# A change to a kernel

A Trainium2 kernel in Tile. Each change is traced through the code before it is run; then its result is given, and at the end why.

## The inputs

From the reference program:

~~~python
D_MODEL = 1024
BATCH = 1
SEQ = 2048
DEPTH = 1
DEC_BATCH = 8
DEC_SEQ = 8
PAST_LEN = 16384
PAGE_SIZE = 128
H_A = 8
DK_A = 128
DV_A = 128
QK_A = H_A * DK_A
D_A = H_A * DV_A
CHUNK = 64
D_B = 1024
CONV_W = 31
PLE_DIM = 256
EPS = 1e-6
SPLIT_SIZES = (QK_A, QK_A, D_A, D_A, D_B, D_B, D_B, D_MODEL, D_MODEL)
N_IN = sum(SPLIT_SIZES)
SPLIT_POINTS = tuple(int(v) for v in np.cumsum(SPLIT_SIZES)[:-1])
kernel_name = "hybrid_hgrn2_conformer_step"
_first_inputs = setup_inputs
_narrow_inputs = setup_inputs
~~~

The reference program's inputs, by name, type and shape:

~~~text
x_prompt: float32 [1, 2048, 1024]
x_sample: float32 [8, 8, 1024]
state_hgrn: float32 [1, 8, 8, 128, 128]
state_conv: float32 [1, 8, 30, 1024]
p_prompt: float32 [1, 1, 2048, 256]
p_sample: float32 [1, 8, 8, 256]
lb_param: float32 [1, 1024]
norm_mix: float32 [1, 1024]
w_in: float32 [1, 1024, 9216]
b_in: float32 [1, 9216]
gnorm_a: float32 [1, 1024]
w_br_a: float32 [1, 1024, 1024]
conv_w: float32 [1, 31, 1024]
conv_b: float32 [1, 1024]
ln_g: float32 [1, 1024]
ln_b: float32 [1, 1024]
w_br_b: float32 [1, 1024, 1024]
w_o: float32 [1, 1024, 1024]
w_ple: float32 [1, 256, 1024]
w_ple_gate: float32 [1, 1024, 1024]
norm_ple: float32 [1, 1024]
norm_final: float32 [1024]
~~~

## The kernel

This version passes the check below. Parts that the changes do not touch are left out, as marked.

~~~python
import bisect
from contextlib import ExitStack
import concourse.bass as bass
import concourse.tile as tile
from concourse import mybir
from concourse._compat import with_exitstack
from concourse.masks import make_identity
F32 = mybir.dt.float32
F32R = mybir.dt.float32r
I32 = mybir.dt.int32
AF = mybir.ActivationFunctionType
ALU = mybir.AluOpType
PSUM = bass.MemoryType.PSUM
DRAM = bass.MemoryType.DRAM
P = 128
KB = 8
D = 1024
NH = 8
SEQ = 2048
NS = 64
T = SEQ + NS
HALF = 1024
G = 512
CW = 31
EPS = 1e-6
TAP_RATIO = 1.6
RAW_LAG = 1
KTS = 7.7
SIN = 1.0
LVT = ((2.0, (1, 2)), (4.25, (4, 8, 16)), (5.4, (32, 64)))
XS = 48
VEC_AT = 6
FILL_PRIO = 0
LNT = (-0.4, 2, 2.6, 4, 5, 8, 8.1, 9.6, 9.1, 10.5)
# ... lines 35 to 37 left out
LAST_W = 0.3
# ... lines 39 to 42 left out
XON = 4.0
EDGE_W = -0.6
EDGE0 = -2.5
EDGE1 = 3.0
START = [(0, 0, "norm", 2), (0, 0, "norm", 3), (0, 3, "turn", 2), (0, 4, "norm", 4), (0, 5, "turn", 3), (0, 7, "norm", 5),
         (1, 3, "turn", 4), (1, 3, "norm", 6), (2, 0, "turn", 5), (2, 1, "norm", 7), (2, 5, "turn", 6), (3, 1, "turn", 7)]
NV = 4
PAIR = 8
WGN = 8
WG0 = 0.4
WG1 = 0.32
WGL = 1.6
MORE = 2
SUMB = 4
SQB = 4
DGB = 1
WO0 = 0.8
WO1 = 0.7
WOL = 3.4
VEC_U = 0
MASK_U = 2
XOUT0 = 24
XOUT_STEP = 10
XIN0 = 7
XIN1 = 12
GATE_BUFS = 4
UNIT_OF = {"q": 0, "f": 1, "v": 2, "za": 3, "ga": 4, "gb": 5, "zb": 6, "ma": 7, "mb": 8}
def view(t, off, dims):
    return bass.AP(t.tensor, t.offset + off, [list(t.ap[0])] + [list(d) for d in dims])
def f32(ap):
    return ap.bitcast(F32)
@with_exitstack
def tile_hybrid_step(
# ... lines 76 to 81 left out
):
# ... lines 83 to 87 left out
    dram = ctx.enter_context(tc.tile_pool(name="dram", bufs=1, space=DRAM))
    g_dr = dram.tile([D, T], F32, name="g_dr")
    cv_dr = dram.tile([D, T], F32, name="cv_dr")
    zb_dr = dram.tile([D, T], F32, name="zb_dr")
    ma_dr = dram.tile([D, T], F32, name="ma_dr")
    am_dr = dram.tile([D, 2, T], F32, name="am_dr")
    xt_dr = dram.tile([D, HALF + NS], F32, name="xt_dr")
    mg_dr = dram.tile([D, T], F32, name="mg_dr")
    const = ctx.enter_context(tc.tile_pool(name="const", bufs=1))
    xres = ctx.enter_context(tc.tile_pool(name="xres", bufs=1))
    st12 = ExitStack()
    wp = st12.enter_context(tc.tile_pool(name="wp", bufs=3, side="right"))
    stg = st12.enter_context(tc.tile_pool(name="stg", bufs=5, side="right"))
    ps_mm = st12.enter_context(tc.tile_pool(name="ps_mm", bufs=3, space=PSUM))
    st1 = ExitStack()
    c1 = st1.enter_context(tc.tile_pool(name="c1", bufs=1))
    h2 = st1.enter_context(tc.tile_pool(name="h2", bufs=2))
    h1 = st1.enter_context(tc.tile_pool(name="h1", bufs=1))
    xp = st1.enter_context(tc.tile_pool(name="xp", bufs=3))
    sm = st1.enter_context(tc.tile_pool(name="sm", bufs=4))
    ps_1 = st1.enter_context(tc.tile_pool(name="ps_1", bufs=1, space=PSUM))
    nmix = c1.tile([P, D], F32, name="nmix")
    ident = const.tile([P, P], F32, name="ident")
    make_identity(nc, ident)
    mhalf = const.tile([P, 1], F32, name="mhalf")
    nc.vector.memset(mhalf, -0.5)
    lead = const.tile([P, 16], F32, name="lead")
    nc.vector.memset(lead, 0.0)
    X = {}
    def x_alloc(slot, cap=None, second=False):
        cap = cap or (512, 576)[slot]
        if slot == 0:
            X[slot] = tuple(xres.tile([P, KB, cap], F32R, tag=f"x0{e}", name=f"x0{e}") for e in "hl")
        else:
            X[slot] = tuple(
                view(xres.tile([P, KB * 576 + 64], F32R, tag=f"x1{e}", name=f"x1{e}"),
                     XS * second, [[cap, KB], [1, cap]]) for e in "hl")
    xt = {}
    def x_load(b):
        n = P if b < 16 else NS
        t = xp.tile([P, D], F32, tag="xt", name="xt", bufs=4)
        xt[b] = t
        src = x_prompt[0, b * P:(b + 1) * P, :] if b < 16 else x_s2
        nc.sync.dma_start(out=t[0:n], in_=src)
    def x_norm(b):
        n = P if b < 16 else NS
        t = xt[b]
        ss = sm.tile([P, 2], F32, tag="xss", name="xss")
        for e in range(2):
            junk = h1.tile([P, G], F32, tag="kt", name="junk")
            nc.scalar.activation(out=junk[0:n], in_=t[0:n, e * G:(e + 1) * G], func=AF.Square, accum_out=ss[0:n, e:e + 1])
        rs = sm.tile([P, 1], F32, tag="xrs", name="xrs")
# ... lines 140 to 145 left out
    def x_turn(b, e, tags):
        xh, xl = X[b // 4 % 2]
        pt = ps_1.tile([P, 4, P], F32, tag=tags[turns[0] % len(tags)], name="xtr")
        turns[0] += 1
        for i in range(4):
            k = 4 * e + i
            nc.tensor.transpose(pt[:, i, :], xt[b][:, P * k:P * (k + 1)], ident)
        c = slice(P * (b % 4), P * (b % 4 + 1))
        h, l = xh[:, 4 * e:4 * e + 4, c], xl[:, 4 * e:4 * e + 4, c]
        nc.scalar.activation(out=h, in_=pt, func=AF.Copy)
        nc.vector.tensor_tensor(out=l, in0=pt, in1=f32(h), op=ALU.subtract)
    xo = {}
    def x_turn_out(b, e):
        n = P if b < 16 else NS
        if e == 0:
            xo[b] = xp.tile([P, KB, P], F32, tag="xt", name="xo", bufs=4)
        pt = ps_mm.tile([P, 4, P], F32, tag="mm", name="xtr")
        for i in range(4):
            k = 4 * e + i
            nc.tensor.transpose(pt[:, i, 0:n], xt[b][0:n, P * k:P * (k + 1)], ident[0:n, 0:n])
        nc.scalar.activation(out=xo[b][:, 4 * e:4 * e + 4, 0:n], in_=pt[:, :, 0:n], func=AF.Copy)
        if e:
            t0 = P * b - HALF
            nc.scalar.dma_start(out=xt_dr[:, t0:t0 + n].rearrange("(k p) t -> p k t", p=P), in_=xo[b][:, :, 0:n])
    def x_in(slot, e):
        if e == 0:
            x_alloc(slot, second=True)
        t0, n = ((0, 512), (512, 576))[slot]
        nc.sync.dma_start(
            out=f32(X[slot][1][:, 4 * e:4 * e + 4, 0:n]),
            in_=xt_dr[G * e:G * (e + 1), t0:t0 + n].rearrange("(k p) t -> p k t", p=P))
    def x_split(slot, k):
        h, l = X[slot][0][:, k, :], X[slot][1][:, k, :]
        nc.scalar.activation(out=h, in_=f32(l), func=AF.Copy)
        nc.vector.tensor_tensor(out=l, in0=f32(l), in1=f32(h), op=ALU.subtract)
# ... lines 181 to 183 left out
    raw0 = wp.tile([P, KB, P], F32, tag="raw", name="raw", bufs=2)
    nc.sync.dma_start(out=raw0, in_=w_in[0][:, D:D + P].rearrange("(k p) c -> p k c", p=P))
    x_load(2)
    x_load(3)
    every = ("tr", "ab", "kv", "o")
    x_alloc(0)
    x_alloc(1)
    vrow = h1.tile([P, P], F32, tag="sg", name="vrow")
    def load_vec(i):
        if i == 0:
            nc.gpsimd.dma_start(out=vrow[0:72], in_=b_in[0].rearrange("(r c) -> r c", c=P))
        elif i == 7:
            nc.gpsimd.dma_start(out=cw_r, in_=conv_w[0])
        else:
            vec = (gnorm_a, conv_b, ln_g, ln_b, norm_ple, lb_param)[i - 1]
            nc.gpsimd.dma_start(out=vrow[64 + 8 * i:72 + 8 * i], in_=vec[0].rearrange("(r c) -> r c", c=P))
    cw_r = view(h2.tile([P, 2, 576], F32, tag="kq", name="cw_r"), 0, [[1, D]])[0:CW]
    for i in range(NV):
        load_vec(i)
    vcol = const.tile([P, P], F32, name="vcol")
    onest = const.tile([P, P], F32, name="onest")
    lbv = c1.tile([P, NH], F32, name="lbv")
    oml = c1.tile([P, NH], F32, name="oml")
    lmx = c1.tile([P, NH], F32, name="lmx")
    cw = c1.tile([P, KB, 32], F32, name="cw")
    dmask = c1.tile([P, 32], F32, name="dmask")
    smask = c1.tile([NS, 8], F32, name="smask")
    lmask = {h: c1.tile([P, 16], I32, name=f"lmask{h}") for h in (1, 2, 4, 8, 16)}
    def bias(kind, j):
        c = UNIT_OF[kind] * 8 + j
        return vcol[:, c:c + 1]
    def vc(i, j):
        c = 72 + 8 * i + j
        return vcol[:, c:c + 1]
    GNA, CB, LNG, LNB, NPLE, LBP = range(6)
    def set_vectors():
        tr = ps_1.tile([P, G], F32, tag="tr", name="tr")
        nc.tensor.transpose(tr[:, 0:120], vrow[0:120], ident[0:120, 0:120])
        for j in range(KB):
            nc.tensor.transpose(tr[:, 128 + 32 * j:128 + 32 * j + CW], cw_r[:, P * j:P * (j + 1)], ident[0:CW, 0:CW])
        nc.vector.tensor_copy(vcol[:, 0:120], tr[:, 0:120])
        nc.vector.tensor_copy(
# ... lines 226 to 235 left out
    def set_masks():
        nc.vector.memset(onest, 1.0 / D)
        nc.vector.tensor_reduce(
            out=dmask, in_=ident.rearrange("p (a t) -> p t a", t=32), axis=mybir.AxisListType.X, op=ALU.add)
        for h, m in lmask.items():
            nb = 16 // h
            red = c1.tile([P, 16], F32, name="red", tag="red", bufs=2)
            nc.vector.tensor_reduce(
                out=red[:, 0:nb], in_=dmask.rearrange("p (b e i) -> p b e i", e=2, i=h)[:, :, 0, :],
                axis=mybir.AxisListType.X, op=ALU.add)
            nc.vector.tensor_copy(
                m.rearrange("p (b i) -> p b i", i=h), red[:, 0:nb].unsqueeze(2).broadcast_to([P, nb, h]))
        nc.vector.tensor_reduce(
            out=smask, in_=ident[0:NS, 0:NS].rearrange("p (b i) -> p b i", i=8), axis=mybir.AxisListType.X, op=ALU.add)
    lvl = [c1.tile([P, 2, 576], F32, name=f"lvl{i}") for i in range(3)]
    at = c1.tile([P, 4, P], F32, name="at")
    at_s = c1.tile([NS, NS], F32, name="at_s")
    qm = c1.tile([P, 8, NS], F32, name="qm")
    s_all = c1.tile([P, NH, P], F32, name="s_all")
    tails = c1.tile([P, NH, 30], F32, name="tails")
    d32p = ps_1.tile([P, 5, 96], F32, name="d32p")
    nc.vector.memset(d32p, 0.0)
    for t in (lvl[0], lvl[1], lvl[2], at, at_s, qm, tails):
# ... lines 259 to 262 left out
        def __init__(self, n, block, xs, c0, evac, extra=0.0):
            self.n, self.block, self.xs, self.c0, self.evac = n, block, xs, c0, evac
            self.pre, self.mid, self.post, self.loads = [], {}, [], None
            self.i = len(units)
            units.append(self)
            clock.append(clock[-1] + n / 512.0 + extra)
    blocks = []
    class Block:
        def __init__(self, src):
            self.src = src
            self.i = len(blocks)
            self.raw = self.hi = self.lo = None
            blocks.append(self)
    def load_raw(b):
        b.raw = wp.tile([P, KB, P], F32, tag="raw", name="raw", bufs=2)
        nc.sync.dma_start(out=b.raw, in_=b.src.rearrange("(k p) c -> p k c", p=P))
    def split_w(b):
        b.hi = wp.tile([P, KB, P], F32R, tag="whi", name="whi")
        b.lo = wp.tile([P, KB, P], F32R, tag="wlo", name="wlo")
        nc.scalar.activation(out=b.hi, in_=b.raw, func=AF.Copy)
        nc.vector.tensor_tensor(out=b.lo, in0=b.raw, in1=f32(b.hi), op=ALU.subtract)
        b.raw = None
# ... lines 285 to 287 left out
    def store(out, in_, lag=0):
        if lag:
            pend.append((now[0] + lag, out, in_))
        else:
            nc.scalar.dma_start(out=out, in_=in_)
    def flush(i):
        keep = [e for e in pend if e[0] > i]
        for e in pend:
            if e[0] <= i:
                nc.scalar.dma_start(out=e[1], in_=e[2])
        pend[:] = keep
    def at_time(t, fn, prio=2):
        todo.append((t, prio, len(todo), fn))
    s_state = {}
    def lvl_row(h):
        i = (h.bit_length() - 1) % 6
        return lvl[i // 2][:, i % 2, :]
    class Hgrn:
        def __init__(self, j, tok0, smp):
            self.j, self.tok0, self.smp = j, tok0, smp
            self.n = 576 if smp else 512
            self.m = 5 if smp else 4
            self.kq = self.rp = self.v = self.za = None
        def alloc_kq(self):
            if self.kq is None:
                self.kq = h2.tile([P, 2, 576], F32, tag="kq", name="kq")
                self.rp = h2.tile([P, 2, 576], F32, tag="rp", name="rp")
                nc.gpsimd.memset(self.rp[:, 0, 0:self.n], 1.0)
        def evac_f(self, ps, o, n):
            self.alloc_kq()
            nc.scalar.activation(out=self.rp[:, 1, o:o + n], in_=ps[:, 0:n], func=AF.Sigmoid, bias=bias("f", self.j))
        def evac_q(self, ps, o, n):
            nc.scalar.activation(out=self.kq[:, 1, o:o + n], in_=ps[:, 0:n], func=AF.Silu, bias=bias("q", self.j))
        def evac_v(self, ps, o, n):
            if o == 0:
                self.vt = h1.tile([P, 576], F32, tag="vt", name="vt")
            nc.scalar.activation(out=self.vt[:, o:o + n], in_=ps[:, 0:n], func=AF.Identity, bias=bias("v", self.j))
        def evac_za(self, ps, o, n):
            if o == 0:
                self.za = h2.tile([P, 576], F32, tag="za", name="za")
            nc.scalar.activation(out=self.za[:, o:o + n], in_=ps[:, 0:n], func=AF.Silu, bias=bias("za", self.j))
        def v_turn(self):
            self.v = h2.tile([P, 4, P], F32, tag="v", name="v")
            pt = ps_1.tile([P, G], F32, tag="tr", name="vtr")
            for c in range(4):
                nc.tensor.transpose(pt[:, P * c:P * (c + 1)], self.vt[:, P * c:P * (c + 1)], ident)
            nc.scalar.activation(out=self.v, in_=pt.rearrange("p (c d) -> p c d", c=4), func=AF.Copy)
        def v_turn_sample(self):
            self.vs = h1.tile([NS, P], F32, tag="vs", name="vs")
            pt = ps_1.tile([P, G], F32, tag="tr", name="vtr")
            nc.tensor.transpose(pt[0:NS, 0:P], self.vt[:, 512:576], ident)
            nc.scalar.activation(out=self.vs, in_=pt[0:NS, 0:P], func=AF.Copy)
            self.s0 = xp.tile([P, 8, P], F32, tag="xt", name="s0", bufs=4)
            nc.sync.dma_start(out=self.s0, in_=state_hgrn[0, :, self.j].rearrange("b k v -> k b v"))
            self.vm = xp.tile([NS, 8, P], F32, tag="xt", name="vm", bufs=4)
            nc.gpsimd.tensor_tensor(
                out=self.vm, in0=self.vs.unsqueeze(1).broadcast_to([NS, 8, P]),
                in1=smask.unsqueeze(2).broadcast_to([NS, 8, P]), op=ALU.mult)
        def prep(self):
            n, j = self.n, self.j
            f = self.rp[:, 1, 0:n]
            nc.vector.tensor_scalar(
                out=f, in0=f, scalar1=oml[:, j:j + 1], scalar2=lbv[:, j:j + 1], op0=ALU.mult, op1=ALU.add)
            nc.scalar.activation(out=self.kq[:, 0, 0:n], in_=f, func=AF.Identity, scale=-1.0, bias=1.0)
            nc.vector.tensor_scalar(out=f, in0=f, scalar1=1e-30, scalar2=None, op0=ALU.max)
        def grow(self, h):
            n = self.n if h <= 4 else 512
            nb = n // (2 * h)
            io = view(self.rp, 0, [[576 + h, 2], [2 * h, nb], [1, h]])
            tt = view(self.rp, 576 + 2 * h - 1, [[-h, 2], [2 * h, nb], [0, h]])
            nc.vector.tensor_tensor(out=io, in0=io, in1=tt, op=ALU.mult)
        def decay(self, h):
            n = self.n if h <= 4 else 512
            nb = n // (2 * h)
            lv = lvl_row(h)
            if h == 1:
                o = view(lv, 1, [[2, n // 2]])
                a, b = (view(t, 577, [[2, n // 2]]) for t in (self.kq, self.rp))
            else:
                o = view(lv, 0, [[h, 2], [2 * h, nb], [1, h]])
                a, b = (view(t, 0, [[576 + h, 2], [2 * h, nb], [1, h]]) for t in (self.kq, self.rp))
            nc.vector.tensor_tensor(out=o, in0=a, in1=b, op=ALU.mult)
        def chunks(self, h):
            for c in range(4):
                yield c, 4
            if self.smp and h <= 4:
                yield 4, 2
        def mm_diag(self):
            for c, nq in self.chunks(0):
                for b in range(nq):
                    o = P * c + 32 * b
                    nc.tensor.matmul(
                        d32p[32 * b:32 * b + 32, c, 0:32], lhsT=self.kq[:, 0, o:o + 32], rhs=self.kq[:, 1, o:o + 32],
                        start=True, stop=True)
        def mm_level(self, h):
            lv = lvl_row(h)
            kk = self.kq[:, 0, :] if h == 1 else lv
            if h == 16:
                self.ab = ps_1.tile([P, 4, P], F32, tag="ab", name="ab")
# ... lines 387 to 402 left out
        def evac_diag(self):
            m = self.m
            self.d32 = h1.tile([P, 5, 32], F32, tag="d32", name="d32")
            nc.vector.tensor_tensor(
                out=self.d32[:, 0:m], in0=d32p[:, 0:m, 0:32], in1=dmask.unsqueeze(1).broadcast_to([P, m, 32]),
                op=ALU.mult)
        def evac_level(self, h):
            m = 4 if h > 4 else self.m
            nb = 16 // h
            src = (view(self.ab, 0, [[P, 4], [16, 1], [1, 16]]) if h == 16 else
                   view(d32p, 16 + 16 * h.bit_length(), [[96, m], [h, nb], [1, h]]))
            nc.vector.copy_predicated(
                view(self.d32, h, [[32, m], [2 * h, nb], [1, h]]),
                view(lmask[h], 0, [[0, m], [h, nb], [1, h]]),
                src)
        def gather(self):
            for b in range(4):
                r = slice(32 * b, 32 * b + 32)
                nc.scalar.activation(out=at[r, :, r], in_=self.d32[r, 0:4, :], func=AF.Copy)
            for b in range(2):
                nc.scalar.activation(
                    out=at[64 * b:64 * b + 32, :, 64 * b + 32:64 * b + 64],
                    in_=self.ab[64 * b:64 * b + 32, :, 64 * b + 32:64 * b + 64], func=AF.Copy)
            nc.scalar.activation(out=at[0:64, :, 64:P], in_=self.ab[0:64, :, 64:P], func=AF.Copy)
            if self.smp:
                for b in range(2):
                    r = slice(32 * b, 32 * b + 32)
                    nc.scalar.activation(out=at_s[r, r], in_=self.d32[r, 4, :], func=AF.Copy)
        def final(self):
            n = self.n
            nc.vector.tensor_tensor(
                out=self.kq[:, :, 0:n], in0=self.kq[:, :, 0:n], in1=self.rp[:, :, 0:n], op=ALU.mult)
            if self.smp:
                nc.vector.tensor_copy(
                    view(qm, 0, [[72, 8], [1, 8]]), self.kq[:, 1, 512:576].rearrange("p (b i) -> p b i", i=8))
        def k_turn(self):
            self.kt = h1.tile([P, 4, P], F32, tag="kt", name="kt")
            pt = ps_1.tile([P, G], F32, tag="tr", name="ktr")
            for c in range(4):
                nc.tensor.transpose(pt[:, P * c:P * (c + 1)], self.kq[:, 0, P * c:P * (c + 1)], ident)
            nc.scalar.activation(out=self.kt, in_=pt.rearrange("p (c d) -> p c d", c=4), func=AF.Copy)
        def k_turn_sample(self):
            self.kts = h1.tile([NS, P], F32, tag="kts", name="kts")
            pt = ps_1.tile([P, G], F32, tag="tr", name="ktr")
            nc.tensor.transpose(pt[0:NS, 0:P], self.kq[:, 0, 512:576], ident)
            nc.scalar.activation(out=self.kts, in_=pt[0:NS, 0:P], func=AF.Copy)
        def mm_kv(self):
            self.kv = ps_1.tile([P, 4, P], F32, tag="kv", name="kv")
            for c in range(4):
                nc.tensor.matmul(self.kv[:, c, :], lhsT=self.kt[:, c, :], rhs=self.v[:, c, :], start=True, stop=True)
        def chain(self):
            j = self.j
            prev = s_state.get(j)
            st = h2.tile([P, 4, P], F32, tag="st", name="st")
            self.s = [prev]
            for c in range(4):
# ... lines 459 to 461 left out
                if prev is None:
                    nc.vector.tensor_copy(out, self.kv[:, c, :])
                else:
                    nc.vector.scalar_tensor_tensor(
                        out=out, in0=prev, scalar=self.rp[:, 1, P * c + P - 1:P * c + P], in1=self.kv[:, c, :],
                        op0=ALU.mult, op1=ALU.add)
                prev = out
# ... lines 469 to 472 left out
        def mm_o(self):
            self.o = ps_1.tile([P, 4, P], F32, tag="o", name="o")
            for c in range(4):
                last = self.s[c] is None
                nc.tensor.matmul(self.o[:, c, :], lhsT=at[:, c, :], rhs=self.v[:, c, :], start=True, stop=last)
                if not last:
                    nc.tensor.matmul(
                        self.o[:, c, :], lhsT=self.kq[:, 1, P * c:P * (c + 1)], rhs=self.s[c], start=False, stop=True)
        def norm(self, o, n, m):
            ss = sm.tile([P, 4], F32, tag="oss", name="oss")
            on = h1.tile([P, 4, P], F32, tag="on", name="on")
            for c in range(m):
                nc.scalar.activation(out=on[0:n, c, :], in_=o[0:n, c, :], func=AF.Square, accum_out=ss[0:n, c:c + 1])
            rs = sm.tile([P, 4], F32, tag="ors", name="ors")
# ... lines 487 to 490 left out
            for c in range(m):
                nc.scalar.activation(out=on[0:n, c, :], in_=o[0:n, c, :], func=AF.Copy, scale=rs[0:n, c:c + 1])
            return on
        def norm_o(self):
            self.on = self.norm(self.o, P, 4)
        def turn_o(self):
            j, t0 = self.j, self.tok0
            pt = ps_1.tile([P, G], F32, tag="tr", name="otr")
            for c in range(4):
                nc.tensor.transpose(pt[:, P * c:P * (c + 1)], self.on[:, c, :], ident)
            g = stg.tile([P, 576], F32, tag="st", name="gst")
            nc.vector.scalar_tensor_tensor(
                out=g[:, 0:G], in0=pt, scalar=vc(GNA, j), in1=self.za[:, 0:G], op0=ALU.mult, op1=ALU.mult)
            store(g_dr[P * j:P * (j + 1), t0:t0 + G], g[:, 0:G], 1)
        def sample_o(self):
            self.os = ps_1.tile([P, 4, P], F32, tag="o", name="os")
            o = self.os[0:NS, 0, :]
            nc.tensor.matmul(o, lhsT=at_s, rhs=self.vs, start=True, stop=False)
            for b in range(8):
                nc.tensor.matmul(o, lhsT=qm[:, b, :], rhs=self.s0[:, b, :], start=False, stop=(b == 7))
        def sample_decay(self):
            dl = self.rp[:, 1, 512:576].rearrange("p (b i) -> p b i", i=8)[:, :, 7:8]
            nc.gpsimd.tensor_tensor(out=self.s0, in0=self.s0, in1=dl.broadcast_to([P, 8, P]), op=ALU.mult)
        def sample_state(self, e):
            kv = ps_1.tile([P, 4, P], F32, tag="kv", name="kvs")
            nc.tensor.matmul(
                kv.rearrange("p b v -> p (b v)"), lhsT=self.kts,
                rhs=self.vm[:, 4 * e:4 * e + 4, :].rearrange("p b v -> p (b v)"), start=True, stop=True)
            s0 = self.s0[:, 4 * e:4 * e + 4, :]
            nc.vector.tensor_tensor(out=s0, in0=s0, in1=kv, op=ALU.add)
            if e:
                store(nh_s[0, :, self.j].rearrange("b k v -> k b v"), self.s0, 1)
        def sample_norm(self):
            self.ons = self.norm(self.os, NS, 1)
        def sample_turn(self):
            j = self.j
            pt = ps_1.tile([P, G], F32, tag="tr", name="otr")
            nc.tensor.transpose(pt[:, 0:NS], self.ons[0:NS, 0, :], ident[0:NS, 0:NS])
            g = stg.tile([P, 576], F32, tag="st", name="gst")
            nc.vector.scalar_tensor_tensor(
                out=g[:, 0:NS], in0=pt[:, 0:NS], scalar=vc(GNA, j), in1=self.za[:, 512:576], op0=ALU.mult, op1=ALU.mult)
            store(g_dr[P * j:P * (j + 1), SEQ:T], g[:, 0:NS], 1)
        def plan(self, t0, tv):
            smp = self.smp
            ev = []
            def put(t, *fns):
                for fn in fns:
                    at_time(t0 + t, fn, 0)
            put(0.0, self.prep)
            for i, h in enumerate((1, 2, 4, 8, 16, 32, 64)):
                put(0.75 * i, lambda h=h: self.decay(h), lambda h=h: self.grow(h))
            for t, hs in LVT:
# ... lines 543 to 566 left out
    class Conv:
        def __init__(self, j, tok0, smp):
            self.j, self.tok0, self.smp = j, tok0, smp
            self.u = None
        def evac_gb(self, ps, n):
            self.sg = h1.tile([P, G], F32, tag="sg", name="sg")
            nc.scalar.activation(out=self.sg[:, 0:n], in_=ps[:, 0:n], func=AF.Sigmoid, bias=bias("gb", self.j))
        def evac_ga(self, ps, o, n):
            j = self.j
            if self.u is None:
                self.u = h2.tile([P, 30 + G], F32, tag="u", name="u")
# ... lines 578 to 580 left out
                if self.smp:
                    self.us = h1.tile([P, 8, 38], F32, tag="us", name="us")
# ... lines 583 to 595 left out
        def taps(self, i0, i1):
            j = self.j
            if i0 == 0:
                self.acc = h2.tile([P, G], F32, tag="acc", name="acc")
# ... lines 600 to 609 left out
        def state_load(self):
            j = self.j
            self.sc = []
            for e in range(2):
                r = stg.tile([P, 576], F32, tag="st", name="scr")[0:120, 0:P]
                nc.sync.dma_start(
                    out=r, in_=state_conv[0, 4 * e:4 * e + 4, :, P * j:P * (j + 1)].rearrange("b r c -> (b r) c"))
                self.sc.append(r)
        def state_in(self):
            pt = ps_mm.tile([P, G], F32, tag="mm", name="sctr")
            for e in range(2):
                nc.tensor.transpose(pt[:, 120 * e:120 * (e + 1)], self.sc[e], ident[0:120, 0:120])
            nc.scalar.activation(
                out=self.us[:, :, 0:30], in_=pt[:, 0:240].rearrange("p (b r) -> p b r", r=30), func=AF.Copy)
        def state_copy(self):
            self.so = stg.tile([P, 576], F32, tag="st", name="sco")[:, 0:240].rearrange("p (e r) -> p e r", e=2)
            nc.scalar.activation(
                out=self.so.rearrange("p e (b r) -> p (e b) r", r=30), in_=self.us[:, :, 8:38], func=AF.Copy)
        def state_out(self):
            j = self.j
            pt = ps_mm.tile([P, G], F32, tag="mm", name="sctr")
# ... lines 631 to 633 left out
            r = stg.tile([P, 576], F32, tag="st", name="sct")[0:120]
# ... lines 635 to 640 left out
        def sample_taps(self, i0, i1):
            j = self.j
            if i0 == 0:
                self.accs = h1.tile([P, 8, 8], F32, tag="accs", name="accs")
# ... lines 645 to 654 left out
        def plan_state(self, t0):
            at_time(t0 - 1.5, self.state_load)
            at_time(t0 + SIN, self.state_in)
            at_time(t0 + SIN + 1, self.state_copy)
            at_time(t0 + SIN + 2, self.state_out)
            for i in range(0, CW, 2):
                at_time(t0 + 2 + 0.2 * i, lambda a=i, b=min(i + 2, CW): self.sample_taps(a, b))
# ... lines 662 to 676 left out
    def spill(dr, j, func, kind, ps, t0, n):
        s = stg.tile([P, 576], F32, tag="st", name="sp")
        nc.scalar.activation(out=s[:, 0:n], in_=ps[:, 0:n], func=func, bias=bias(kind, j))
        store(dr[P * j:P * (j + 1), t0:t0 + n], s[:, 0:n])
# ... lines 681 to 746 left out
    class GLoad:
        def __init__(self, slot, t0, n):
            self.slot, self.t0, self.n = slot, t0, n
            self.parts = []
        def load(self, pool, tag, shape, bufs, k0, k1, o, n):
            self.load_to(pool.tile(shape, F32, tag=tag, name="gl", bufs=bufs), shape, k0, k1, o, n)
        def load_to(self, t, shape, k0, k1, o, n):
            v = view(t, 0, [[shape[-1] if len(shape) == 3 else n, k1 - k0], [1, n]])
            t0 = self.t0 + o
            nc.sync.dma_start(out=v, in_=g_dr[P * k0:P * k1, t0:t0 + n].rearrange("(k p) t -> p k t", p=P))
            self.parts.append((v, k0, k1, o, n))
        def split(self, k):
            xh, xl = X[self.slot]
            for v, k0, k1, o, n in self.parts:
                if k0 <= k < k1:
                    nc.scalar.activation(out=xh[:, k, o:o + n], in_=v[:, k - k0, :], func=AF.Copy)
                    nc.vector.tensor_tensor(
                        out=xl[:, k, o:o + n], in0=v[:, k - k0, :], in1=f32(xh[:, k, o:o + n]), op=ALU.subtract)
    def evac_a(dm, t0, n):
        rows = slice(P * dm, P * (dm + 1))
        box = {}
        def pre():
            box["m"] = stg.tile([P, 576], F32, tag="st", name="mal")
            nc.sync.dma_start(out=box["m"][:, 0:n], in_=ma_dr[rows, t0:t0 + n])
        def evac(ps):
            s = box["m"][:, 0:n]
            nc.vector.tensor_tensor(out=s, in0=ps[:, 0:n], in1=s, op=ALU.mult)
            store(am_dr[rows, 1, t0:t0 + n], s, 1)
        return pre, evac
    def evac_b(dm, t0, n):
        rows = slice(P * dm, P * (dm + 1))
        box = {}
        def pre():
            box["m"] = p2["io"].tile([P, 2, G], F32, tag="gate", name="gate", bufs=GATE_BUFS)
            nc.sync.dma_start(out=box["m"][:, :, 0:n], in_=am_dr[rows, :, t0:t0 + n])
        def evac(ps):
            m, a = box["m"][:, 0, 0:n], box["m"][:, 1, 0:n]
            nc.vector.tensor_tensor(out=m, in0=ps[:, 0:n], in1=m, op=ALU.mult)
            nc.vector.tensor_tensor(out=a, in0=m, in1=a, op=ALU.add)
            store(mg_dr[rows, t0:t0 + n], a, 1)
        return pre, evac
# ... lines 788 to 805 left out
    def open_p2():
        flush(10 ** 6)
        st1.close()
        st2 = ExitStack()
        p2["st"] = st2
        p2["sb"] = st2.enter_context(tc.tile_pool(name="p2", bufs=1, reuse_waits="tile"))
        p2["io"] = st12.enter_context(tc.tile_pool(name="p2r", bufs=1, side="right", reuse_waits="tile"))
        p2["ps"] = st2.enter_context(tc.tile_pool(name="p2ps", bufs=1, space=PSUM, reuse_waits="tile"))
        p2["mm"] = p2["ps"], MORE
    def cv_slot(wide):
        return ("cvw", [P, KB, 320], 2) if wide else ("cv", [P, KB, 256], 4)
    class LnGroup:
        def __init__(self, slot, t0, n):
            self.slot, self.t0, self.n = slot, t0, n
        def load(self):
            n, t0 = self.n, self.t0
            tag, shape, bufs = cv_slot(t0 in (256, 1280, 1792))
            self.cv = p2["sb"].tile(shape, F32, tag=tag, name="cv", bufs=bufs)
            nc.sync.dma_start(out=self.cv[:, :, 0:n], in_=cv_dr[:, t0:t0 + n].rearrange("(k p) t -> p k t", p=P))
        def mean(self, i):
            n = self.n
            if i == 0:
                self.sum = p2["sb"].tile([P, 320], F32, tag="sum", name="sum", bufs=SUMB)
            c = slice(0, P) if i == 0 else slice(P, n)
            nc.vector.tensor_reduce(
                out=self.sum[:, c], in_=self.cv[:, :, c].rearrange("p k t -> p t k"), axis=mybir.AxisListType.X,
                op=ALU.add)
        def mean_mm(self):
            n = self.n
            self.mu = p2["ps"].tile([P, 320], F32, tag="mu", name="mu")
            nc.tensor.matmul(self.mu[:, 0:n], lhsT=onest, rhs=self.sum[:, 0:n], start=True, stop=True)
        def center(self):
            n = self.n
            self.sum = p2["sb"].tile([P, 320], F32, tag="sum", name="sum", bufs=SUMB)
            for k in range(KB):
                c = self.cv[:, k, 0:n]
                nc.vector.tensor_tensor(out=c, in0=c, in1=self.mu[:, 0:n], op=ALU.subtract)
                if k == 0:
                    nc.scalar.activation(out=self.sum[:, 0:n], in_=c, func=AF.Square)
                else:
                    sq = p2["sb"].tile([P, 320], F32, tag="sq", name="sq", bufs=SQB)
                    nc.scalar.activation(out=sq[:, 0:n], in_=c, func=AF.Square)
                    nc.gpsimd.tensor_tensor(out=self.sum[:, 0:n], in0=self.sum[:, 0:n], in1=sq[:, 0:n], op=ALU.add)
        def chunks(self):
            return [(i, min(P, self.n - P * i)) for i in range((self.n + P - 1) // P)]
        def var_mm(self):
            self.vr = p2["ps"].tile([P, 4], F32, tag="vr", name="vr")
            for i, m in self.chunks():
                nc.tensor.matmul(
                    self.vr[0:m, i:i + 1], lhsT=self.sum[:, P * i:P * i + m], rhs=onest[:, 0:1], start=True, stop=True)
        def rstd(self):
            self.diag = p2["sb"].tile([P, 3, P], F32, tag="diag", name="diag", bufs=DGB)
            v = p2["sb"].tile([P, 4], F32, tag="v4", name="v4", bufs=2)
# ... lines 859 to 868 left out
        def rstd_mm(self):
            self.rs = p2["ps"].tile([P, 320], F32, tag="rs", name="rs")
            for i, m in self.chunks():
                nc.tensor.matmul(
                    self.rs[:, P * i:P * i + m], lhsT=onest[0:m], rhs=self.diag[0:m, i, 0:m], start=True, stop=True)
        def load_z(self):
            n, t0 = self.n, self.t0
            self.z = p2["sb"].tile([P, KB, 320], F32, tag="zb", name="zb")
            nc.sync.dma_start(out=self.z[:, :, 0:n], in_=zb_dr[:, t0:t0 + n].rearrange("(k p) t -> p k t", p=P))
        def scale(self):
            n = self.n
            for k in range(KB):
                c = self.cv[:, k, 0:n]
                nc.vector.tensor_tensor(out=c, in0=c, in1=self.rs[:, 0:n], op=ALU.mult)
                nc.scalar.activation(out=c, in_=c, func=AF.Silu, scale=vc(LNG, k), bias=vc(LNB, k))
                nc.gpsimd.tensor_tensor(out=c, in0=c, in1=self.z[:, k, 0:n], op=ALU.mult)
        def split(self, k):
            n = self.n
            xh, xl = X[self.slot]
            o = self.t0 - (0, 512, 1024, 1536)[min(self.t0 // 512, 3)]
            c = self.cv[:, k, 0:n]
            nc.scalar.activation(out=xh[:, k, o:o + n], in_=c, func=AF.Copy)
            nc.vector.tensor_tensor(out=xl[:, k, o:o + n], in0=c, in1=f32(xh[:, k, o:o + n]), op=ALU.subtract)
    def x_steps(steps, tags):
        for i, at, op, b in steps:
            u = units[i]
            if op == "load":
                u.mid.setdefault(at, []).append(lambda b=b: x_load(b))
            elif op == "norm":
                u.mid.setdefault(at, []).append(lambda b=b: x_norm(b))
            else:
                u.mid.setdefault(at, []).append(lambda b=b: x_turn(b, 0, tags))
                u.mid.setdefault(at + 2, []).append(lambda b=b: x_turn(b, 1, tags))
# ... lines 902 to 945 left out
    def fill(slot, first_use, parts, second=False):
        last = max(u.i for u in units[:first_use] if u.xs == slot)
        us = units[last + 1:first_use]
        pieces = [(p, k) for p in parts for k in range(KB)]
        at_time(clock[us[0].i], lambda: x_alloc(slot, second=second), 0)
        for i, (p, k) in enumerate(pieces):
            at_time(clock[us[i * len(us) // len(pieces)].i], lambda p=p, k=k: p.split(k), FILL_PRIO)
    def next_use(slot, i):
        return next(u.i for u in units[i:] if u.xs == slot)
# ... lines 955 to 959 left out
    def big_load(src, k, e):
        r = stg.tile([P, 576], F32, tag="st", name="bwr")[:, 0:G]
        nc.sync.dma_start(out=r, in_=src[P * k:P * (k + 1), G * e:G * (e + 1)])
        late["r", e, k] = r
    def big_split(hi, lo, k, e):
        r = late["r", e, k]
        nc.scalar.activation(out=hi[:, k, 0:G], in_=r, func=AF.Copy)
        nc.vector.tensor_tensor(out=lo[:, k, 0:G], in0=r, in1=f32(hi[:, k, 0:G]), op=ALU.subtract)
    def open_p3():
        flush(10 ** 6)
        p2["st"].close()
        p2["mm"] = st12.enter_context(tc.tile_pool(name="p3ps", bufs=1, space=PSUM, reuse_waits="tile")), MORE + 2
        pool = ctx.enter_context(tc.tile_pool(name="p3w", bufs=1, reuse_waits="tile"))
        late["wo"] = [(pool.tile([P, KB, G], F32R, name=f"woh{e}"), pool.tile([P, KB, G], F32R, name=f"wol{e}"))
                    for e in range(2)]
        late["io"] = pool
    def load_wo(e, k):
        big_load(w_o[0], k, e)
    def load_wg(k):
        big_load(w_ple_gate[0], k, 0)
    def split_wg(k):
        if k == 0:
            x_alloc(0, G)
        big_split(X[0][0], X[0][1], k, 0)
    def split_wo(e, k):
        big_split(late["wo"][e][0], late["wo"][e][1], k, e)
    class Out:
        def __init__(self, i, b):
            self.i, self.b = i, b
            self.pair = b == 16
            self.last = i == 16
            self.n = NS if self.pair else P
        def load_m(self):
            b, n = self.b, self.n
            self.mr = late["io"].tile([P, KB, P], F32, tag="mgr", name="mgr", bufs=2)[:, :, 0:n]
            nc.sync.dma_start(out=self.mr, in_=mg_dr[:, b * P:b * P + n].rearrange("(k p) t -> p k t", p=P))
        def split_m(self):
            n = self.n
            io = late["io"] if self.i % 2 == 0 else p3
            t = io.tile([P, 2 * KB, P], F32R, tag="mgi", name="mgi", bufs=1)
            self.mh, self.ml = t[:, 0:KB], t[:, KB:2 * KB]
            lo = self.mh[:, :, n:2 * n] if self.pair else self.ml
            nc.scalar.activation(out=self.mh[:, :, 0:n], in_=self.mr, func=AF.Copy)
            nc.vector.tensor_tensor(out=lo, in0=self.mr, in1=f32(self.mh[:, :, 0:n]), op=ALU.subtract)
        def load(self):
            b, n = self.b, self.n
            self.h = p3.tile([P, D], F32, tag="h", name="h", bufs=3)
            nc.sync.dma_start(out=self.h[0:n], in_=x_prompt[0, b * P:(b + 1) * P, :] if b < 16 else x_s2)
        def load_p(self):
            b, n = self.b, self.n
            self.p = p3.tile([P, 256], F32, tag="p", name="p")
            nc.sync.dma_start(out=self.p[0:n], in_=p_prompt[0, 0, b * P:(b + 1) * P, :] if b < 16 else p_s2)
        def gemm(self, lh, ll, w, e, kn, sl=None):
            ps = ps3.tile([P, G], F32, tag="ps", name="ps")
            s = slice(0, G) if sl is None else sl
            ops = ((lh, w[0]), (lh, w[1])) if self.pair else ((lh, w[0]), (lh, w[1]), (ll, w[0]))
            for k in range(kn):
                for i, (a, c) in enumerate(ops):
                    nc.tensor.matmul(
                        ps, lhsT=a[:, k, :], rhs=c[:, k, s],
                        start=(k == 0 and i == 0), stop=(k == kn - 1 and i == len(ops) - 1))
            return ps
        def join(self, ps):
            n = self.n
            t = p3.tile([P, G], F32, tag="bwr", name="join")
            nc.vector.tensor_copy(t[0:n], ps[n:2 * n])
            nc.vector.tensor_tensor(out=t[0:n], in0=ps[0:n], in1=t[0:n], op=ALU.add)
            return t
        def out_proj(self, e):
            n = self.n
            ps = self.gemm(self.mh, self.ml, wo[e], e, KB)
            h = self.h[0:n, e * G:(e + 1) * G]
            nc.vector.tensor_tensor(out=h, in0=ps[0:n], in1=h, op=ALU.add)
            if self.pair:
                nc.vector.tensor_tensor(out=h, in0=ps[n:2 * n], in1=h, op=ALU.add)
            self.square(e)
            if e == 0:
                return
            rs = self.rstd()
            self.hs = p3.tile([P, D], F32, tag="hs", name="hs", bufs=1)
            nc.vector.tensor_scalar(out=self.hs[0:n], in0=self.h[0:n], scalar1=rs[0:n], scalar2=None, op0=ALU.mult)
        def turn_p(self):
            n = self.n
            self.ph = p3.tile([P, 2, P], F32R, tag="ph", name="ph", bufs=2)
            self.pl = p3.tile([P, 2, P], F32R, tag="pl", name="pl", bufs=2)
            pt = ps3.tile([P, 4, P], F32, tag="ps", name="pt")
            for i in range(2):
                nc.tensor.transpose(pt[:, i, 0:n], self.p[0:n, P * i:P * (i + 1)], ident[0:n, 0:n])
            lo = self.ph[:, :, n:2 * n] if self.pair else self.pl
            nc.scalar.activation(out=self.ph[:, :, 0:n], in_=pt[:, 0:2, 0:n], func=AF.Copy)
            nc.vector.tensor_tensor(
                out=lo, in0=pt[:, 0:2, 0:n], in1=f32(self.ph[:, :, 0:n]), op=ALU.subtract)
        def turn(self):
            n = self.n
            if not self.last:
                self.th = p3.tile([P, KB, P], F32R, tag="th", name="th", bufs=1)
                self.tl = p3.tile([P, KB, P], F32R, tag="tl", name="tl", bufs=1)
            else:
                t = p3.tile([P, 2 * KB, P], F32R, tag="mgi", name="thl", bufs=1)
                self.th, self.tl = t[:, 0:KB], t[:, KB:2 * KB]
            lo = self.th[:, :, n:2 * n] if self.pair else self.tl
            for e in range(2):
                pt = ps3.tile([P, 4, P], F32, tag="ps", name="pt")
                for i in range(4):
                    k = 4 * e + i
                    nc.tensor.transpose(pt[:, i, 0:n], self.hs[0:n, P * k:P * (k + 1)], ident[0:n, 0:n])
                for i in range(4):
                    k = 4 * e + i
                    nc.scalar.activation(out=self.th[:, k, 0:n], in_=pt[:, i, 0:n], func=AF.Copy, scale=vc(NPLE, k))
                for i in range(4):
                    k = 4 * e + i
                    nc.vector.scalar_tensor_tensor(
                        out=lo[:, k, :], in0=pt[:, i, 0:n], scalar=vc(NPLE, k), in1=f32(self.th[:, k, 0:n]),
                        op0=ALU.mult, op1=ALU.subtract)
        def gate(self, e):
# ... lines 1075 to 1082 left out
            g = p3.tile([P, G], F32, tag="g", name="g")
# ... lines 1084 to 1099 left out
        def square(self, e):
            n = self.n
            if e == 0:
                self.ss = p3.tile([P, 2], F32, tag="ss", name="ss", bufs=4)
            junk = p3.tile([P, G], F32, tag="g", name="junk")
            nc.scalar.activation(
                out=junk[0:n], in_=self.h[0:n, e * G:(e + 1) * G], func=AF.Square, accum_out=self.ss[0:n, e:e + 1])
        def rstd(self):
            n, ss = self.n, self.ss
            rs = p3.tile([P, 1], F32, tag="rs3", name="rs3", bufs=4)
            nc.gpsimd.tensor_tensor(out=rs[0:n], in0=ss[0:n, 0:1], in1=ss[0:n, 1:2], op=ALU.add)
            nc.gpsimd.tensor_scalar(out=rs[0:n], in0=rs[0:n], scalar1=1.0 / D, scalar2=EPS, op0=ALU.mult, op1=ALU.add)
            nc.gpsimd.tensor_tensor(out=rs[0:n], in0=rs[0:n], in1=mhalf[0:n], op=ALU.pow)
            return rs
    outs = [Out(i, b) for i, b in enumerate([*range(PAIR), 16, *range(PAIR, 16)])]
# ... lines 1115 to 1118 left out
    def ln_plan(g, t0):
        steps = (g.load, lambda: g.mean(0), lambda: g.mean(1), g.mean_mm, g.center, g.var_mm, g.rstd, g.rstd_mm,
                 g.load_z, g.scale)
        for dt, fn in zip(LNT, steps):
            at_time(t0 + dt, fn)
# ... lines 1124 to 1155 left out
    for i, u in enumerate(units):
# ... lines 1157 to 1163 left out
        if "mm" in p2 and i % (3 + p2["mm"][1]) >= 3:
            ps = p2["mm"][0].tile([P, G], F32, tag="mm", name="mm", bufs=p2["mm"][1])
        else:
            ps = ps_mm.tile([P, G], F32, tag="mm", name="mm")
# ... lines 1168 to 1185 left out
    ps3 = ctx.enter_context(tc.tile_pool(name="ps3", bufs=8, space=PSUM, reuse_waits="tile"))
    p3 = ctx.enter_context(tc.tile_pool(name="p3", bufs=2, reuse_waits="tile"))
    outs[1].split_m()
    nfin = p3.tile([P, D], F32, name="nfin", bufs=1)
    wph = p3.tile([P, 2, D], F32R, name="wph", bufs=1)
    wpl = p3.tile([P, 2, D], F32R, name="wpl", bufs=1)
    def split_late(src, hi, lo, i):
        r = p3.tile([P, G], F32, tag=("bwr", "g")[i % 2], name="bwr")
        nc.sync.dma_start(out=r, in_=src)
        nc.scalar.activation(out=hi, in_=r, func=AF.Copy)
        nc.vector.tensor_tensor(out=lo, in0=r, in1=f32(hi), op=ALU.subtract)
    def ple_weights():
        for k in range(2):
            for e in range(2):
                c = slice(G * e, G * (e + 1))
                split_late(w_ple[0][P * k:P * (k + 1), c], wph[:, k, c], wpl[:, k, c], e)
    def gate_weights(e, ks):
        if wg[e] is None:
            if e or not WGN:
                x_alloc(e, G)
            wg[e] = X[e]
        for k in ks:
            split_late(w_ple_gate[0][P * k:P * (k + 1), G * e:G * (e + 1)], wg[e][0][:, k, :], wg[e][1][:, k, :], k)
    def out_proj(b):
        for e in range(2):
            outs[b].out_proj(e)
    def gate(b):
        for e in range(2):
            outs[b].gate(e)
    outs[0].load()
    outs[0].load_p()
    outs[1].load()
    out_proj(0)
    outs[2].load_m()
    ple_weights()
    outs[1].load_p()
    gate_weights(0, range(WGN, 8))
    outs[1].out_proj(0)
    outs[0].turn_p()
    outs[0].turn()
    outs[1].out_proj(1)
    outs[2].split_m()
    gate_weights(1, range(0, 8))
    nc.sync.dma_start(out=nfin, in_=norm_final.rearrange("(a d) -> a d", a=1).broadcast_to([P, D]))
    outs[2].load()
    outs[3].load_m()
    gate(0)
    outs[1].turn_p()
    for b in range(1, 16):
        outs[b].turn()
        outs[b + 1].load_p()
        out_proj(b + 1)
        if b < 15:
            outs[b + 2].split_m()
            outs[b + 2].load()
            if b < 14:
                outs[b + 3].load_m()
            gate(b)
            outs[b + 1].turn_p()
    outs[16].turn_p()
    outs[15].gate(0)
    outs[16].turn()
    outs[15].gate(1)
    gate(16)
_INS = ['x_prompt', 'x_sample', 'state_hgrn', 'state_conv', 'p_prompt', 'p_sample', 'lb_param', 'norm_mix', 'w_in',
        'b_in', 'gnorm_a', 'w_br_a', 'conv_w', 'conv_b', 'ln_g', 'ln_b', 'w_br_b', 'w_o', 'w_ple', 'w_ple_gate',
        'norm_ple', 'norm_final']
_OUTS = [((1, 2048, 1024), 'float32'), ((8, 8, 1024), 'float32'), ((1, 1, 8, 128, 128), 'float32'),
         ((1, 1, 30, 1024), 'float32'), ((1, 8, 8, 128, 128), 'float32'), ((1, 8, 30, 1024), 'float32')]
def kernel(**inputs):
# ... lines 1256 to 1262 left out
    for name in _INS:
        a = _np.ascontiguousarray(inputs[name])
        arrays[f"in_{name}_dram"] = a
        args.append(nc.dram_tensor(f"in_{name}_dram", a.shape, _mybir.dt.from_np(a.dtype), kind="ExternalInput").ap())
    for i, (shape, dtype) in enumerate(_OUTS):
        dt = _mybir.dt.from_np(_np.dtype(dtype))
        args.append(nc.dram_tensor(f"out_{i}_dram", shape, dt, kind="ExternalOutput").ap())
# ... lines 1270 to 1274 left out
~~~

## The check

Each version is built for the chip and then run in the instruction-level simulator with its race detector on. The run must end, and the outputs must be finite and agree with the reference within bounds. A version can fail by a data race, a semaphore race, a deadlock, NaN or inf, wrong values, a read of memory that it has not written, or a refusal by the build. The simulator fills memory that was never written with NaN and refuses most reads of bytes that still belong to an earlier tile. Tile gives a tile its slot at its first write; tiles of one tag take their slots in the order in which the code first writes them, while other ready work may be reordered; a deadlock over slots is found when the kernel is built.

## Change 1, to the kernel above

~~~diff
--- before.py
+++ after.py
@@ -69,6 +69,8 @@
 UNIT_OF = {"q": 0, "f": 1, "v": 2, "za": 3, "ga": 4, "gb": 5, "zb": 6, "ma": 7, "mb": 8}
 def view(t, off, dims):
     return bass.AP(t.tensor, t.offset + off, [list(t.ap[0])] + [list(d) for d in dims])
+def sixteens(t):
+    return t.rearrange("p (g t) -> p g t", t=32)[:, :, 0:16]
 def f32(ap):
     return ap.bitcast(F32)
 @with_exitstack
@@ -207,7 +209,7 @@
     lmx = c1.tile([P, NH], F32, name="lmx")
     cw = c1.tile([P, KB, 32], F32, name="cw")
     dmask = c1.tile([P, 32], F32, name="dmask")
-    smask = c1.tile([NS, 8], F32, name="smask")
+    smask = c1.tile([P, 2], F32, name="smask")
     lmask = {h: c1.tile([P, 16], I32, name=f"lmask{h}") for h in (1, 2, 4, 8, 16)}
     def bias(kind, j):
         c = UNIT_OF[kind] * 8 + j
@@ -246,16 +248,18 @@
             nc.vector.tensor_copy(
                 m.rearrange("p (b i) -> p b i", i=h), red[:, 0:nb].unsqueeze(2).broadcast_to([P, nb, h]))
         nc.vector.tensor_reduce(
-            out=smask, in_=ident[0:NS, 0:NS].rearrange("p (b i) -> p b i", i=8), axis=mybir.AxisListType.X, op=ALU.add)
+            out=smask, in_=dmask.rearrange("p (x e i) -> p e x i", e=2, i=8), axis=mybir.AxisListType.XY, op=ALU.add)
     lvl = [c1.tile([P, 2, 576], F32, name=f"lvl{i}") for i in range(3)]
     at = c1.tile([P, 4, P], F32, name="at")
     at_s = c1.tile([NS, NS], F32, name="at_s")
     qm = c1.tile([P, 8, NS], F32, name="qm")
+    ks = c1.tile([P, P], F32, name="ks")
+    vg = c1.tile([P, P], F32, name="vg")
     s_all = c1.tile([P, NH, P], F32, name="s_all")
     tails = c1.tile([P, NH, 30], F32, name="tails")
     d32p = ps_1.tile([P, 5, 96], F32, name="d32p")
     nc.vector.memset(d32p, 0.0)
-    for t in (lvl[0], lvl[1], lvl[2], at, at_s, qm, tails):
+    for t in (lvl[0], lvl[1], lvl[2], at, at_s, qm, ks, vg, tails):
         nc.vector.memset(t, 0.0)
     units = []
     clock = [0.0]
@@ -322,6 +326,10 @@
             if o == 0:
                 self.vt = h1.tile([P, 576], F32, tag="vt", name="vt")
             nc.scalar.activation(out=self.vt[:, o:o + n], in_=ps[:, 0:n], func=AF.Identity, bias=bias("v", self.j))
+            if o + n > G:
+                nc.scalar.activation(
+                    out=sixteens(vg), in_=ps[:, G - o:n].rearrange("p (g t) -> p g t", g=4), func=AF.Identity,
+                    bias=bias("v", self.j))
         def evac_za(self, ps, o, n):
             if o == 0:
                 self.za = h2.tile([P, 576], F32, tag="za", name="za")
@@ -336,13 +344,14 @@
             self.vs = h1.tile([NS, P], F32, tag="vs", name="vs")
             pt = ps_1.tile([P, G], F32, tag="tr", name="vtr")
             nc.tensor.transpose(pt[0:NS, 0:P], self.vt[:, 512:576], ident)
+            nc.tensor.transpose(pt[:, P:2 * P], vg, ident)
             nc.scalar.activation(out=self.vs, in_=pt[0:NS, 0:P], func=AF.Copy)
             self.s0 = xp.tile([P, 8, P], F32, tag="xt", name="s0", bufs=4)
             nc.sync.dma_start(out=self.s0, in_=state_hgrn[0, :, self.j].rearrange("b k v -> k b v"))
-            self.vm = xp.tile([NS, 8, P], F32, tag="xt", name="vm", bufs=4)
-            nc.gpsimd.tensor_tensor(
-                out=self.vm, in0=self.vs.unsqueeze(1).broadcast_to([NS, 8, P]),
-                in1=smask.unsqueeze(2).broadcast_to([NS, 8, P]), op=ALU.mult)
+            self.vm = h1.tile([P, 2, P], F32, tag="vm", name="vm")
+            nc.vector.tensor_tensor(
+                out=self.vm, in0=pt[:, P:2 * P].unsqueeze(1).broadcast_to([P, 2, P]),
+                in1=smask.unsqueeze(2).broadcast_to([P, 2, P]), op=ALU.mult)
         def prep(self):
             n, j = self.n, self.j
             f = self.rp[:, 1, 0:n]
@@ -433,6 +442,7 @@
             nc.vector.tensor_tensor(
                 out=self.kq[:, :, 0:n], in0=self.kq[:, :, 0:n], in1=self.rp[:, :, 0:n], op=ALU.mult)
             if self.smp:
+                nc.vector.tensor_copy(sixteens(ks), self.kq[:, 0, 512:576].rearrange("p (g t) -> p g t", g=4))
                 nc.vector.tensor_copy(
                     view(qm, 0, [[72, 8], [1, 8]]), self.kq[:, 1, 512:576].rearrange("p (b i) -> p b i", i=8))
         def k_turn(self):
@@ -442,10 +452,10 @@
                 nc.tensor.transpose(pt[:, P * c:P * (c + 1)], self.kq[:, 0, P * c:P * (c + 1)], ident)
             nc.scalar.activation(out=self.kt, in_=pt.rearrange("p (c d) -> p c d", c=4), func=AF.Copy)
         def k_turn_sample(self):
-            self.kts = h1.tile([NS, P], F32, tag="kts", name="kts")
+            self.kts = h1.tile([P, P], F32, tag="kts", name="kts")
             pt = ps_1.tile([P, G], F32, tag="tr", name="ktr")
-            nc.tensor.transpose(pt[0:NS, 0:P], self.kq[:, 0, 512:576], ident)
-            nc.scalar.activation(out=self.kts, in_=pt[0:NS, 0:P], func=AF.Copy)
+            nc.tensor.transpose(pt[:, 0:P], ks, ident)
+            nc.scalar.activation(out=self.kts, in_=pt[:, 0:P], func=AF.Copy)
         def mm_kv(self):
             self.kv = ps_1.tile([P, 4, P], F32, tag="kv", name="kv")
             for c in range(4):
@@ -512,12 +522,13 @@
             dl = self.rp[:, 1, 512:576].rearrange("p (b i) -> p b i", i=8)[:, :, 7:8]
             nc.gpsimd.tensor_tensor(out=self.s0, in0=self.s0, in1=dl.broadcast_to([P, 8, P]), op=ALU.mult)
         def sample_state(self, e):
-            kv = ps_1.tile([P, 4, P], F32, tag="kv", name="kvs")
-            nc.tensor.matmul(
-                kv.rearrange("p b v -> p (b v)"), lhsT=self.kts,
-                rhs=self.vm[:, 4 * e:4 * e + 4, :].rearrange("p b v -> p (b v)"), start=True, stop=True)
-            s0 = self.s0[:, 4 * e:4 * e + 4, :]
-            nc.vector.tensor_tensor(out=s0, in0=s0, in1=kv, op=ALU.add)
+            kvs = [ps_1.tile([P, 4, P], F32, tag=tag, name="kvs") for tag in ("kv", "ab")]
+            for i, kv in enumerate(kvs):
+                r = slice(64 * e + 32 * i, 64 * e + 32 * i + 32)
+                nc.tensor.matmul(kv[:, 0:2, :], lhsT=self.kts[r], rhs=self.vm[r], start=True, stop=True)
+            for i, kv in enumerate(kvs):
+                s0 = self.s0[:, 4 * e + 2 * i:4 * e + 2 * i + 2, :]
+                nc.vector.tensor_tensor(out=s0, in0=s0, in1=kv[:, 0:2, :], op=ALU.add)
             if e:
                 store(nh_s[0, :, self.j].rearrange("b k v -> k b v"), self.s0, 1)
         def sample_norm(self):
@@ -1216,7 +1227,6 @@
     outs[0].load_p()
     outs[1].load()
     out_proj(0)
-    outs[2].load_m()
     ple_weights()
     outs[1].load_p()
     gate_weights(0, range(WGN, 8))
@@ -1224,8 +1234,9 @@
     outs[0].turn_p()
     outs[0].turn()
     outs[1].out_proj(1)
+    gate_weights(1, range(0, 8))
+    outs[2].load_m()
     outs[2].split_m()
-    gate_weights(1, range(0, 8))
     nc.sync.dma_start(out=nfin, in_=norm_final.rearrange("(a d) -> a d", a=1).broadcast_to([P, D]))
     outs[2].load()
     outs[3].load_m()
~~~

### Trace

1. The hunks, in order.
- New helper `sixteens(t)`: columns 32g..32g+15, g = 0..3, as [P,4,16].
- `smask` goes from [NS,8] to [P,2], reduced from `dmask` over XY.
- New `ks` and `vg`, [P,P] in `c1`, join the zeroing loop.
- `evac_v` gains a second ScalarE read of `ps`, into `vg`.
- `v_turn_sample` adds a transpose into `pt[:, P:2 * P]`. `vm` becomes [P,2,P], tag "vm" in `h1` (one slot), written by VectorE.
- `final` copies the sample keys into `ks`. `k_turn_sample` transposes `ks`, and `kts` is now [P,P].
- `sample_state` uses two PSUM tiles, tags "kv" and "ab", with 32-row operands.
- Tail: `outs[2].load_m()` and `gate_weights(1, ...)` move.

2. Does the new mask select the right tokens? `dmask[p,t]` is 1 where p % 32 == t. The view `p (x e i) -> p e x i` with e=2, i=8 has x=2, so `smask[p,e]` sums t = 16x+8e+i. Row 0 gives e=0, row 8 gives e=1, and row 96+15 = 111 (t=15) gives e=1. Rows 16..31 also get a one, so correctness there depends on zero data (step 3). The operand has three free dims, and the reduction stays in the free dimension, as VectorE requires. `dmask` is written just before, in the same `set_masks`.

3. Who writes `vg` and `ks`? The loop memsets both. `evac_v` writes only columns 32g..32g+15. The guard `o + n > G` is false for 512-token heads (o+n = 512). For samples the last piece has o+n = 576, so `ps[:, G - o:n]` is 64 wide. It splits as [4,16], matching `sixteens(vg)`. The bias is per partition, i.e. per value channel, as for `vt`. Token 512+16g+t lands in column 32g+t. After the transpose, rows 32g+16..32g+31 are zero, hence finite zero times the stray ones of `smask`. `ks` is filled in `final` after the product with `rp`, the same values the old transpose took from `kq`.

4. Can a single `vg` or `ks` be overwritten early? Both are fixed tiles, so trace order decides the values. The next `evac_v` at o=0 takes the only "vt" slot, and `v_turn_sample` reads `vt`. Had the next head's write been traced before that read, the old code might have deadlocked over the slot. So `vg` is likely read before the next head writes it. `ks` lives from `final` to `k_turn_sample` at `KTS = 7.7`. The last level is planned at 0.75·6 = 4.5, so `final` falls between. An overlap needs the next sample head within about three clock units, yet its q, f, v and za alone add over four for its own columns. The exact plan lines are left out.

5. Are the two transposes and their readers safe in the "tr" bank? Output is 64 rows × columns 0:128, then 128 rows × 128:256, 1 KiB of a 2 KiB bank. A later start flag clears bits, not data, as the Trainium skill's PSUM page states, and neither transpose accumulates. ScalarE reads the first part and VectorE the second, in the same bank and quadrants. They are one tile, and Tile orders same-bank accesses of different engines. The multiply has one PSUM tensor input and one SBUF input, which is legal on VectorE. Moving it off GpSimd was necessary, and the code does so.

6. Does the state matmul compute each batch? Let g = 2e+i, r = 32g..32g+31. (e,i) = (0,0): rows 0..31, batches 0,1, `s0[:, 0:2]`. (0,1): rows 32..63, `s0[:, 2:4]`. (1,1): rows 96..127, `s0[:, 6:8]`. Operand `lhsT` is [32,128], `rhs` [32,2,128], output [128,2,128], 256 fp32, under one bank. Both operands start at the same quadrant, and row 96 is one of the row positions given by the skill's TensorE page.

7. Do different row tiles meet in one bank? The PSUM page forbids concurrent writes from different row tiles into one bank × quadrant. Within a call i=0 writes "kv" and i=1 writes "ab", two live tiles and so two banks. The e=1 call (rows 64 and 96) allocates anew, and its first write waits for the release of the e=0 tiles, whose last accessor is the VectorE add. Full-array matmuls that used these banks earlier are likewise separated by a released tile. No collision.

8. Could "ab" or "vm" deadlock? "ab" has one slot. A head holds it from `mm_level(16)` (4.25) through `gather`, after levels 32 and 64 (5.4). A cycle needs a sample state traced inside that window of the following head. Nine kinds of 512 or 576 columns per head give an average spacing above nine, so the next window opens near 13, while the sample work follows 7.7. "vm" must be free before the next `v_turn_sample`; the spacing of sample heads is about twice that. The lines giving the times of `sample_state` and `v_turn_sample` are in the omitted plan. No printed order forms a cycle. The same one-slot discipline already binds `vs` and `kts`.

9. Space: growth is `ks` 512 + `vg` 512 + `vm` 1024 bytes, 2 KiB. Phase 1 totals roughly: const 1632, xres 70144, wp 32768, stg 11520, c1 29056, h2 39664, h1 11584, xp 16384, sm about 640: 213392, then 215440. That is above 208 KiB, but so was the old version. Resolved by phase 3 of the passing code: const and xres 71776, `p3w` 81920, and `p3` about 67840 give 221536 from printed tags alone. The build accepts that, so its limit exceeds the new phase 1 total by some 6 KiB. No refusal for space follows.

10. Is the s0 chain intact? `sample_o` reads `vs`, still written. `sample_decay` updates `s0` on GpSimd, and VectorE then adds. Tile orders both by access. Dropping `vm` from tag "xt" only frees one of four slots.

11. Tail: `outs[2].load_m()` still precedes `outs[2].split_m()`, and `outs[3].load_m()` follows. "mgr" has two slots, and the tiles of outs 0 and 1 have been split by then. `gate_weights(1)` only rewrites X[1] and cycles "bwr" and "g", each read at once. `wg[1]` is ready before `gate(0)`.

12. Weighing: masks, indices, zero gaps, banks and space all close. The riskiest new access is the matmul on `self.kts[r]` into the "ab" slot. Its bank separation is closed by `for tag in ("kv", "ab")`; its slot timing rests on the head spacing, with the exact plan unseen. The forecast is a pass, with a residual risk of a slot deadlock.

Verdict before the run: it passes the check (chance of passing: 80 in 100).

### Result

The version passed the check. It also gave the right result on a Trainium2 chip.

## Why change 1 passed

A near version failed with a data race:

~~~text
PsumBankConflict: PSUM bank conflict (core 0): PE WRITE(kvs_9934) and the earlier PE WRITE(kvs_9934) both use PSUM bank 6, partitions 0-31, and nothing orders them: the earlier instruction is PE instruction #6612 and engine PE is only synchronized with PE instructions through #6555. PSUM collision: two Tensor Engine matmuls from different row tiles (stationary operands at SBUF partitions 0 and 32, tiling mode 32x128) write the same PSUM bank quadrant (partitions 0-127 and 0-127) without ordering. The PE array runs different row tiles of one tiling mode concurrently; on trn2 this is NRT error 1004 (PSUM_COLLISION) at 4 or more fp32 columns per matmul and silently wrong sums at 1-2 columns.
[cut]
~~~

From that version to this one:

~~~diff
--- before.py
+++ after.py
@@ -523,10 +523,11 @@
             nc.gpsimd.tensor_tensor(out=self.s0, in0=self.s0, in1=dl.broadcast_to([P, 8, P]), op=ALU.mult)
         def sample_state(self, e):
-            kv = ps_1.tile([P, 4, P], F32, tag="kv", name="kvs")
-            for i in range(2):
+            kvs = [ps_1.tile([P, 4, P], F32, tag=tag, name="kvs") for tag in ("kv", "ab")]
+            for i, kv in enumerate(kvs):
                 r = slice(64 * e + 32 * i, 64 * e + 32 * i + 32)
-                nc.tensor.matmul(kv[:, 2 * i:2 * i + 2, :], lhsT=self.kts[r], rhs=self.vm[r], start=True, stop=True)
-            s0 = self.s0[:, 4 * e:4 * e + 4, :]
-            nc.vector.tensor_tensor(out=s0, in0=s0, in1=kv, op=ALU.add)
+                nc.tensor.matmul(kv[:, 0:2, :], lhsT=self.kts[r], rhs=self.vm[r], start=True, stop=True)
+            for i, kv in enumerate(kvs):
+                s0 = self.s0[:, 4 * e + 2 * i:4 * e + 2 * i + 2, :]
+                nc.vector.tensor_tensor(out=s0, in0=s0, in1=kv[:, 0:2, :], op=ALU.add)
             if e:
                 store(nh_s[0, :, self.j].rearrange("b k v -> k b v"), self.s0, 1)
~~~

The fragile place is `sample_state`, where one call issues two 32-row matmuls, `lhsT=self.kts[r], rhs=self.vm[r]`. For e=0 they start at SBUF partitions 0 and 32, so they are different row tiles, and each writes all 128 output partitions. `for tag in ("kv", "ab")` gives each its own live PSUM tile and therefore its own bank. Between the e=0 and e=1 calls, each tag's only slot must be released by the VectorE add before it is written again.

The near version had one "kv" tile and wrote `kv[:, 2 * i:2 * i + 2, :]`. Its two halves are disjoint columns of one 2 KiB bank. The message names exactly that pair: both writes are `kvs_9934`, in bank 6, with stationary operands at partitions 0 and 32 in mode 32x128, and nothing orders them.

The deciding rule is that different row tiles of one tiling mode may not write one bank and quadrant unordered. The message states it, and so does the Trainium skill's PSUM page; disjoint columns do not help. At 256 fp32 columns per matmul, the message's case is error 1004. The near version on a chip is not run. The passing version was right on the chip.

The rest holds because `ks` and `vg` are zeroed and only the `sixteens` columns are filled, so the stray ones of `smask` multiply zeros.

The trace in hindsight. The forecast was right. Step 7 decided it: it asked whether row tiles meet in a bank and closed that with the two tags, which is what the near version's failure confirms. Step 6 supplied the start rows.

The recount gives roughly 215440 bytes for phase 1 and 221536 for phase 3, a gap of some 6 KiB, and a 64-column slice for the sample piece in step 3.

Steps 4 and 8 rested on left-out plan lines: the place of `final`, the spacing of sample heads and the window "near 13" were estimates. The pass settles the "ab" slot doubt, because the build found no deadlock, and the space doubt, because the build accepted the kernel.

To carry over. When one matmul is split into matmuls on 32-partition slices of the operands, check that slices starting at different partitions write different PSUM banks or quadrants, or are ordered; disjoint columns of one bank and quadrant are not enough.
